# A change to a kernel

A Trainium2 kernel in Tile. Each change is traced through the code before it is run; then its result is given, and at the end why.

## The inputs

From the reference program:

~~~python
D_MODEL = 1024
BATCH = 1
SEQ = 256
DEPTH = 2
D_FF = 2816
FFN_RESIDUAL_SCALE = 0.5
EPS = 1e-6
BLOCK_Q = 128
A_WIDTH = 512
A_CONV = 3
B_WIDTH = 512
B_CONV = 31
C_HEADS = 4
C_QK_DIM = 64
C_V_DIM = 2 * C_QK_DIM
C_QK_WIDTH = C_HEADS * 2 * C_QK_DIM
C_V_WIDTH = C_HEADS * C_V_DIM
D_HEADS = 8
D_HEAD_DIM = 64
D_WIDTH = D_HEADS * D_HEAD_DIM
N_BRANCHES = 4
IN_SPLITS = (A_WIDTH, A_WIDTH, A_WIDTH,
             2 * B_WIDTH,
             C_QK_WIDTH, C_QK_WIDTH, C_V_WIDTH,
             D_WIDTH, D_WIDTH, D_WIDTH, D_HEADS,
             N_BRANCHES * D_MODEL)
IN_WIDTH = sum(IN_SPLITS)
GRID_W = 64
ROPE_THETA = 10000.0
HEAD_DIM = 64
BLOCK = 128
WINDOW = 128
A_HEADS = 6
A_KV_HEADS = 2
B_HEADS = 6
B_KV_HEADS = 2
C_NOPE = 64
C_ROPE = 32
C_V = 64
C_Q_RANK = 192
C_KV_RANK = 128
A_W = A_HEADS * HEAD_DIM
A_KV_W = A_KV_HEADS * HEAD_DIM
B_W = B_HEADS * HEAD_DIM
B_KV_W = B_KV_HEADS * HEAD_DIM
C_W = C_HEADS * C_V
MIX_W = A_W + B_W + C_W
IN_COLS = 2656
def setup_inputs(seed=0):
    out = dict(first_inputs(seed))
    for name, value in second_inputs(seed + 1).items():
        if name != "x":
            out[name + "_2"] = value
    return out
def setup_inputs(seed=0):
    import zlib
    import numpy as np
    out = dict(_drawn_inputs(seed))
    spreads = {}
    factors = {'b_conv_b': 2.764,
     'b_ln_b': 5.746,
     'c_lam_k2': 8.0,
     'norm_g_2': 8.0,
     'a_q_norm_2': 8.0,
     'a_k_norm_2': 8.0,
     'b_sink_2': 8.0,
     'c_q_norm_2': 8.0,
     'c_kv_norm_2': 8.0,
     'final_g_2': 2.676}
    for name, (base, spread) in spreads.items():
        noise = np.random.default_rng([zlib.crc32(name.encode()), seed]).standard_normal(out[name].shape)
        drawn = base * np.exp(spread * noise) if base else spread * noise
        out[name] = __import__('jax').numpy.asarray(drawn.astype(out[name].dtype))
    for name, factor in factors.items():
        out[name] = (out[name] * factor).astype(out[name].dtype)
    return out
~~~

## The kernel

This version passes the check below. Parts that the changes do not touch are left out, as marked.

~~~python
import math
import concourse.bass as bass
import concourse.tile as tile
from concourse import mybir
from concourse._compat import with_exitstack
F32 = mybir.dt.float32
F32R = mybir.dt.float32r
BF16 = mybir.dt.bfloat16
AF = mybir.ActivationFunctionType
ALU = mybir.AluOpType
AX = mybir.AxisListType
PSUM = bass.MemoryType.PSUM
P = 128
DM = 1024
SEQ = 256
NTB = SEQ // P
KD = DM // P
DFF = 2816
DEPTH = 2
EPS = 1e-6
NEG = -1.0e30
BIG = 3.0e38
SUB_COLS = 1024
N_RAW = 4
N_SUB = 8
RATE = 0.8
WINDOW = 4
BRANCHES = ["a", "d", "b", "c"]
GATE_OFF = {"a": 5640, "b": 5640 + DM, "c": 5640 + 2 * DM, "d": 5640 + 3 * DM}
FF_PANELS = [(i * 512, 512) for i in range(DFF // 512)]
FF_LAST = (DFF // 512 * 512, DFF % 512)
MIX_PANELS = {
    "ac": (512, 512), "ax": (1024, 512), "ab": (0, 512), "bg": (2048, 512), "ba": (1536, 512),
    "dv": (5120, 512), "dq": (4096, 512), "dk": (4608, 512), "cq": (2560, 512), "ck": (3072, 512), "cv": (3584, 512),
}
TWO_PANELS = {
    "c1": (2048, 352), "aqk": (0, 512), "avg": (512, 512), "cg": (2400, 256), "bqk": (1024, 512), "bvg": (1536, 512),
}
OUT_ORDER = [6, 7, 0, 1, 2, 3, 4, 5]
class Stream:
    def __init__(self, nc, raw_p, sub_p):
        self.nc, self.raw_p, self.sub_p = nc, raw_p, sub_p
        self.subs = []
        self.first = {}
        self.chunks = {}
        self.raw = {}
        self.pair = {}
        self.next_raw = 0
        self.next_sub = 0
        self.used = 0
        self.free = 0
    def plan(self, key, parts, chunks, order=None):
        n = sum(c for _, c in parts)
        order = order or list(range(chunks))
        ks = 1 if order != sorted(order) else max(1, min(chunks, SUB_COLS // n))
        self.first[key] = (len(self.subs), ks)
        self.chunks[key] = chunks
        for i in range(0, chunks, ks):
            self.subs.append((parts, order[i], min(ks, chunks - i), n))
    def _load(self, j):
        parts, k0, ks, n = self.subs[j]
        t = self.raw_p.tile([P, SUB_COLS], F32, tag="raw", name="raw")
        v = t[:, : ks * n].rearrange("p (k n) -> p k n", n=n)
        c = 0
        for src, m in parts:
            rows = src[k0 * P : (k0 + ks) * P, :]
            self.nc.sync.dma_start(out=v[:, :, c : c + m], in_=rows.rearrange("(k p) n -> p k n", p=P))
            c += m
        self.raw[j] = t
    def load(self, upto):
        while self.next_raw <= min(upto, len(self.subs) - 1):
            self._load(self.next_raw)
            self.next_raw += 1
    def _split(self):
        j = self.next_sub
        self.next_sub += 1
        self.load(j + N_RAW - 1)
        _, _, ks, n = self.subs[j]
        src = self.raw.pop(j)[:, : ks * n]
        hi = self.sub_p.tile([P, SUB_COLS], F32R, tag="whi", name="whi")
        lo = self.sub_p.tile([P, SUB_COLS], F32R, tag="wlo", name="wlo")
        self.nc.scalar.copy(hi[:, : ks * n], src)
        self.nc.vector.tensor_tensor(out=lo[:, : ks * n], in0=src, in1=hi[:, : ks * n].bitcast(F32), op=ALU.subtract)
        self.pair[j] = (hi, lo)
    def ahead(self):
        while self.next_sub < min(self.free + N_SUB, len(self.subs)):
            self._split()
        self.free = self.used
    def get(self, key, k):
        f, ks = self.first[key]
        j = f + k // ks
        while self.next_sub <= j:
            self._split()
        n = self.subs[j][3]
        hi, lo = self.pair[j]
        o = (k % ks) * n
        return hi[:, o : o + n], lo[:, o : o + n]
    def done(self, key, k):
        f, ks = self.first[key]
        j = f + k // ks
        if (k + 1) % ks == 0 or k + 1 == self.chunks[key]:
            assert j == self.used
            self.pair.pop(j)
            self.used = j + 1
@with_exitstack
def encoder_kernel(ctx, tc, I, C, out, upto=None):
    nc = tc.nc
    V, S, G, T = nc.vector, nc.scalar, nc.gpsimd, nc.tensor
    def pool(name, bufs, space=None):
        if space is None:
            return ctx.enter_context(tc.tile_pool(name=name, bufs=bufs))
        return ctx.enter_context(tc.tile_pool(name=name, bufs=bufs, space=space))
    W = Stream(nc, pool("raw", N_RAW), pool("sub", N_SUB))
# ... lines 114 to 128 left out
    def t2(nm, w=512, dt=F32):
        return t2_p.tile([P, w], dt, tag="t2", name=nm)
    def small(nm, w=1):
        return s_p.tile([P, w], F32, tag=nm, name=nm)
    def tb(t):
        return slice(t * P, (t + 1) * P)
    def acc_ps(nm):
        return ps_acc.tile([P, 512], F32, tag="acc", name=nm)
    def mm_ps():
        return ps_mm.tile([P, 512], F32, tag="mm", name="mm")
    nhalf = c_p.tile([P, 8], F32, name="nhalf")
    V.memset(nhalf, -0.5)
    ident = c_p.tile([P, P], F32, name="ident")
    h = [h_p.tile([P, DM], F32, name=f"h{t}") for t in range(NTB)]
    def cols(w, c0, n):
        return (w[:, c0 : c0 + n], n)
    def plan_ffn(l, w):
        g, u, d = I[f"ffn{w}_w_gate"][l], I[f"ffn{w}_w_up"][l], I[f"ffn{w}_w_down"][l]
        for i, (c0, n) in enumerate(FF_PANELS):
            W.plan((l, w, "g", i), [cols(g, c0, n)], KD)
            W.plan((l, w, "u", i), [cols(u, c0, n)], KD)
        W.plan((l, w, "gu"), [cols(g, *FF_LAST), cols(u, *FF_LAST)], KD)
        W.plan((l, w, "d"), [cols(d, 0, DM)], DFF // P)
    for l in range(DEPTH):
        plan_ffn(l, 1)
        for nm, (c0, n) in MIX_PANELS.items():
            W.plan((l, "m", nm), [cols(I["w_in"][l], c0, n)], KD)
        for b in BRANCHES:
            for i in range(2):
                W.plan((l, "m", "g" + b, i), [cols(I["w_in"][l], GATE_OFF[b] + 512 * i, 512)], KD)
                W.plan((l, "m", "o" + b, i), [cols(I[b + "_w_out"][l], 512 * i, 512)], 4)
        W.plan((l, "m", "wo"), [cols(I["w_o"][l], 0, DM)], KD)
        plan_ffn(l, 2)
    for l in range(DEPTH):
        for nm, (c0, n) in TWO_PANELS.items():
            W.plan((l, "s", nm), [cols(I["w_in_2"][l], c0, n)], KD)
        W.plan((l, "s", "wo"), [cols(I["w_out_2"][l], 0, DM)], KD, order=OUT_ORDER)
    clock = [0]
    later = []
    work = []
    filler = []
    purse = [0.0]
    ready = set()
    def defer(fn, d=3):
        later.append((clock[0] + d, fn))
    def step(q, w):
        try:
            cost, d = next(w[2])
            w[0] = clock[0] + d
            return cost
        except StopIteration:
            q.remove(w)
            return 0.0
    def start(name, gens):
        work.extend([0, name, g] for g in gens)
    def slot():
        clock[0] += 1
        W.ahead()
        due = [x for x in later if x[0] <= clock[0]]
        later[:] = [x for x in later if x[0] > clock[0]]
        for _, fn in due:
            fn()
        purse[0] = min(purse[0] + RATE, 2 * RATE)
        for w in list(work[:WINDOW]):
            if purse[0] > 0 and w[0] <= clock[0]:
                purse[0] -= step(work, w)
        while filler and purse[0] > 0:
            purse[0] -= step(filler, filler[0])
    def finish(name):
        for q in (filler, work):
            while True:
                mine = [w for w in q if w[1] == name][:WINDOW]
                if not mine:
                    break
                for w in mine:
                    step(q, w)
    def flush():
        while later:
            later.pop(0)[1]()
    def bcast(src, n, pl, tag):
        t = pl.tile([P, n], F32, tag=tag, name=tag)
        nc.sync.dma_start(out=t, in_=src.partition_broadcast(P))
        return t
    def rpow(ms, w=1, tag="rstd", n=1.0, more=None):
        m = small(tag + "m", w)
        if more is not None:
            V.tensor_scalar(out=m, in0=ms, scalar1=more, scalar2=EPS, op0=ALU.add, op1=ALU.add)
        else:
            V.tensor_scalar(out=m, in0=ms, scalar1=1.0 / n, scalar2=EPS, op0=ALU.mult, op1=ALU.add)
        r = small(tag, w)
        G.tensor_tensor(out=r, in0=m, in1=nhalf[:, :w], op=ALU.pow)
        return r
    def sumsq(src, w, scale=1.0, acc=None):
        j = t2("junk", DM, BF16)
        if acc is None:
            acc = small("ss")
        S.activation(j[:, :w], src, AF.Square, scale=scale, accum_out=acc)
        return acc
    def tr_ps():
        return ps_tr.tile([P, 512], F32, tag="tr", name="tr")
    def tr(p, src, n=4, w=P):
        for i in range(n):
            T.transpose(p[:w, i * P : (i + 1) * P], src[:, i * w : (i + 1) * w], ident)
    def c3(p, n):
        return p[:, : n * P].rearrange("p (c t) -> p c t", t=P)
    def heads(x, nh):
        return x.rearrange("p (h d) -> p h d", h=nh)
    def split_ps(p, hi, lo, scale=None):
        if scale is None:
            S.copy(hi, p)
            V.tensor_tensor(out=lo, in0=p, in1=hi.bitcast(F32), op=ALU.subtract)
        else:
            S.activation(hi, p, AF.Copy if isinstance(scale, float) else AF.Identity, scale=scale)
            V.scalar_tensor_tensor(out=lo, in0=p, scalar=scale, in1=hi.bitcast(F32), op0=ALU.mult, op1=ALU.subtract)
    def pair8(nm):
        return [b8_p.tile([P, KD, SEQ], F32R, tag="b8", name=nm + x) for x in "hl"] + [set()]
    def pair4(nm):
        t = b8_p.tile([P, 2, 4, SEQ], F32R, tag="b8", name=nm)
        return [t[:, 0], t[:, 1], set()]
    def to_T(src, X, t, c0=0, n=4, scale=None):
        p = tr_ps()
        tr(p, src, n)
        split_ps(c3(p, n), X[0][:, c0 : c0 + n, tb(t)], X[1][:, c0 : c0 + n, tb(t)], scale)
        X[2].update((c, t) for c in range(c0, c0 + n))
    def to_T32(src, dst, t):
        p = tr_ps()
        tr(p, src, 4)
        S.copy(dst[:, :, tb(t)], c3(p, 4))
    def start_norm(gvec):
        gB = bcast(gvec, DM, g_p, "g")
        X = pair8("u")
        rs = {}
        def go(t, d):
            x = x4_p.tile([P, DM], F32, tag="x4", name="xg")
            for i in range(2):
                sl = slice(i * 512, (i + 1) * 512)
                V.tensor_tensor(out=x[:, sl], in0=h[t][:, sl], in1=gB[:, sl], op=ALU.mult)
                fn = lambda sl=sl, i=i: to_T(x[:, sl], X, t, c0=4 * i)
                if d:
                    defer(fn, d + i)
                else:
                    fn()
            rs[t] = rpow(sumsq(h[t], DM, scale=1.0 / 32), tag=f"rs{t}")
        return X, rs, go
    def first_norm(gvec):
        g8 = c_p.tile([KD, P], F32, name="g8")
        nc.sync.dma_start(out=g8, in_=gvec.rearrange("(k p) -> k p", p=P))
        nc.sync.dma_start(out=ident, in_=C["ident"])
        gT = c_p.tile([P, KD], F32, name="gT")
        X = pair8("u")
        rs = {}
        def prep():
            p = tr_ps()
            T.transpose(p[:, 0:KD], g8, ident[:KD, :KD])
            V.tensor_copy(gT, p[:, 0:KD])
        def go(t):
            for c0 in (0, 4):
                p = tr_ps()
                tr(p, h[t][:, c0 * P : (c0 + 4) * P])
                for c in range(4):
                    k = c0 + c
                    split_ps(p[:, tb(c)], X[0][:, k, tb(t)], X[1][:, k, tb(t)], gT[:, k : k + 1])
                    X[2].add((k, t))
            rs[t] = rpow(sumsq(h[t], DM, scale=1.0 / 32), tag=f"rs{t}")
        return X, rs, prep, go
    def start_final():
        gB = bcast(I["final_g_2"], DM, g_p, "g")
        def go(t, d):
            x = x4_p.tile([P, DM], F32, tag="x4", name="xf")
            ms = []
            for i in range(2):
                sl = slice(i * 512, (i + 1) * 512)
                V.tensor_tensor(out=x[:, sl], in0=h[t][:, sl], in1=gB[:, sl], op=ALU.mult)
                ms.append(sumsq(h[t][:, sl], 512, scale=1.0 / 32, acc=small(f"ss{i}")))
            r = rpow(ms[0], tag="fin", more=ms[1])
            for i in range(2):
                sl = slice(i * 512, (i + 1) * 512)
                if i == 0:
                    S.activation(x[:, sl], x[:, sl], AF.Identity, scale=r)
                else:
                    V.tensor_scalar(out=x[:, sl], in0=x[:, sl], scalar1=r, scalar2=None, op0=ALU.mult)
                (nc.sync if i == 0 else nc.scalar).dma_start(out=out[0, tb(t), sl], in_=x[:, sl])
        return None, None, go
    def mm3(outs, X, xk, t, key, k, first, last, extra=None):
        wh, wl = W.get(key, k)
        assert (xk, t) in X[2]
        c = 0
        cuts = []
        for o in outs:
            cuts.append((o, wh[:, c : c + o.shape[-1]], wl[:, c : c + o.shape[-1]]))
            c += o.shape[-1]
        if extra:
            cuts.append((extra[0], extra[1][:, xk], extra[2][:, xk]))
        for o, a, b in cuts:
            T.matmul(o, lhsT=X[0][:, xk, tb(t)], rhs=a, start=first, stop=False)
            T.matmul(o, lhsT=X[0][:, xk, tb(t)], rhs=b, start=False, stop=False)
        for o, a, _ in cuts:
            T.matmul(o, lhsT=X[1][:, xk, tb(t)], rhs=a, start=False, stop=last)
        if t == NTB - 1:
            W.done(key, k)
    def block(key, X, n, t, evac, nk=KD, extra=None):
        p = mm_ps()
        if extra:
            p2 = tr_ps()[:, : extra[0].shape[-1]]
        for k in range(nk):
            mm3([p[:, :n]], X, k, t, key, k, k == 0, k == nk - 1, (p2, *extra) if extra else None)
            if k % 2 == 1 and k < nk - 1:
                slot()
        evac(t, (p, p2) if extra else p)
        slot()
    def panels(jobs, X, nk=KD):
        for t in range(NTB):
            for key, n, evac in jobs:
                block(key, X, n, t, evac, nk)
    def panel(key, X, n, evac, nk=KD, extra=None):
        for t in range(NTB):
            block(key, X, n, t, evac, nk, extra)
    def wide(key, XK, nk, tail):
        acc = [[acc_ps("acc") for _ in range(2)] for t in range(NTB)]
        for k in range(nk - tail):
            for t in range(NTB):
                X, xk = XK(k)
                mm3(acc[t], X, xk, t, key, k, k == 0, k == nk - 1)
                slot()
        for t in range(NTB):
            for k in range(nk - tail, nk):
                X, xk = XK(k)
                mm3(acc[t], X, xk, t, key, k, k == 0, k == nk - 1)
                if k < nk - 1:
                    slot()
            yield t, acc[t]
            slot()
    def post(acc, t, gB, scale):
        ms = [sumsq(acc[i], 512, scale=1.0 / 32, acc=small(f"ss{i}")) for i in range(2)]
        r = rpow(ms[0], tag="post", more=ms[1])
        x = x4_p.tile([P, DM], F32, tag="x4", name="xp")
        for i in range(2):
            sl = slice(i * 512, (i + 1) * 512)
            V.scalar_tensor_tensor(out=x[:, sl], in0=acc[i], scalar=r, in1=gB[:, sl], op0=ALU.mult, op1=ALU.mult)
            V.scalar_tensor_tensor(out=h[t][:, sl], in0=x[:, sl], scalar=scale, in1=h[t][:, sl], op0=ALU.mult, op1=ALU.add)
    def sandwich(key, XK, nk, tail, pg, scale, nxt):
        state = nxt()
        for t, acc in wide(key, XK, nk, tail):
            post(acc, t, pg, scale)
            if state:
                state[2](t, 5)
        return state
    def ffn(l, w, U, rs, nxt):
        pg = bcast(I[f"ffn{w}_post_g"][l], DM, g_p, "g")
        H = [pair8("ht") for _ in range(3)]
        jobs = []
        for i, (c0, n) in enumerate(FF_PANELS):
            sg = {}
            def ev_g(t, p, sg=sg):
                sg[t] = t2("sg")
                S.activation(sg[t], p, AF.Silu, scale=rs[t])
            def ev_u(t, p, sg=sg, i=i):
                x = t2("hx")
                V.scalar_tensor_tensor(out=x, in0=p, scalar=rs[t], in1=sg[t], op0=ALU.mult, op1=ALU.mult)
                defer(lambda: to_T(x, H[i // 2], t, c0=4 * (i % 2)))
            jobs += [((l, w, "g", i), n, ev_g), ((l, w, "u", i), n, ev_u)]
        def ev_gu(t, p):
            x = t2("sgu")
            S.activation(x[:, :256], p[:, :256], AF.Silu, scale=rs[t])
            V.scalar_tensor_tensor(out=x[:, 256:], in0=p[:, 256:], scalar=rs[t], in1=x[:, :256], op0=ALU.mult, op1=ALU.mult)
            defer(lambda: to_T(x[:, 256:], H[2], t, c0=4, n=2), 4)
        n0 = 0 if (l, w) == (0, 1) else 2
        panels(jobs[:n0], U)
        for k, n, ev in jobs[n0:]:
            panel(k, U, n, ev)
        panel((l, w, "gu"), U, 512, ev_gu)
        return sandwich((l, w, "d"), lambda k: (H[k // KD], k % KD), DFF // P, 6, pg, 0.5, nxt)
    def mixer(l, U, rs, tab, nxt):
        lam_init = 0.8 - 0.6 * math.exp(-0.3 * l)
        def key(*a):
            return (l, "m") + a
        def scaled(dst, p, t):
            S.activation(dst, p, AF.Identity, scale=rs[t])
        pg = bcast(I["mix_post_g"][l], DM, g_p, "g")
        fb = bcast(I["d_forget_b"][l], 8, l_p, "fb")
        sub_g = l_p.tile([P, 1], F32, tag="subg", name="subg")
        nlam = l_p.tile([P, 1], F32, tag="nlam", name="nlam")
        cw = l_p.tile([P, 4, 37], F32, tag="cw", name="cw")
        hrs = {}
        rows = t2("rows")
        r0 = 0
        for src, n in ((I["b_conv_w"][l], 31), (I["b_conv_b"][l : l + 1], 1), (I["b_ln_g"][l : l + 1], 1), (I["b_ln_b"][l : l + 1], 1), (I["a_conv_w"][l], 3)):
            nc.sync.dma_start(out=rows[r0 : r0 + n, :], in_=src)
            r0 += n
        nc.sync.dma_start(out=sub_g, in_=I["c_subln_g"][l].rearrange("(p o) -> p o", o=1))
        lv = t2("lamv", 256).rearrange("p (i d) -> p i d", i=4)
        for i, nm in enumerate(("q1", "k1", "q2", "k2")):
            nc.sync.dma_start(out=lv[:, i, :], in_=I["c_lam_" + nm][l].partition_broadcast(P))
        def vectors():
            p = tr_ps()
            for c in range(4):
                T.transpose(p[:, c * P : c * P + 37], rows[:37, c * P : (c + 1) * P], ident[:37, :37])
            V.tensor_copy(cw, c3(p, 4)[:, :, 0:37])
            for t in range(NTB):
                hrs[t] = small(f"hrs{t}")
                V.tensor_scalar(out=hrs[t], in0=rs[t], scalar1=0.5, scalar2=None, op0=ALU.mult)
            V.tensor_scalar(out=sub_g, in0=sub_g, scalar1=1.0 - lam_init, scalar2=None, op0=ALU.mult)
            lj = t2("lamj", 64)
            ls2 = small("lams", 2)
            for i in range(2):
                V.tensor_tensor_reduce(lj, lv[:, 2 * i, :], lv[:, 2 * i + 1, :], 1.0, 0.0, ALU.mult, ALU.add, ls2[:, i : i + 1])
            return ls2
        st = {}
        yp = y_p.tile([P, 4, SEQ + 2], F32, tag="y", name="yp")
        G.memset(yp[:, :, 0:2], 0.0)
        def ev_ac(t, p):
            st["ac", t] = t2("ac")
            scaled(st["ac", t], p, t)
        def to_y(x, y, o, t):
            q = tr_ps()
            tr(q, x)
            S.copy(y[:, :, o + t * P : o + (t + 1) * P], c3(q, 4))
        def ev_ax(t, p):
            x = t2("pa")
            V.scalar_tensor_tensor(out=x, in0=p, scalar=rs[t], in1=st.pop(("ac", t)), op0=ALU.mult, op1=ALU.mult)
            defer(lambda: to_y(x, yp, 2, t))
        ca = x4_p.tile([P, 4, SEQ], F32, tag="x4", name="ca")
        def conv_a():
            for c in range(4):
                V.tensor_scalar(out=ca[:, c], in0=yp[:, c, 0:SEQ], scalar1=cw[:, c, 34:35], scalar2=None, op0=ALU.mult)
                for j in (1, 2):
                    V.scalar_tensor_tensor(out=ca[:, c], in0=yp[:, c, j : j + SEQ], scalar=cw[:, c, 34 + j : 35 + j], in1=ca[:, c], op0=ALU.mult, op1=ALU.add)
                yield 0.8, 0
        OT = {}
        def ev_ab(t, p):
            x = t2("ab")
            scaled(x, p, t)
            def fn():
                if t == 0:
                    finish("conv_a")
                    OT["a"] = pair4("at")
                q = tr_ps()
                tr(q, x)
                f = c3(t2("af"), 4)
                V.tensor_tensor(out=f, in0=c3(q, 4), in1=ca[:, :, tb(t)], op=ALU.mult)
                hi, lo = OT["a"][0][:, :, tb(t)], OT["a"][1][:, :, tb(t)]
                S.copy(hi, f)
                V.tensor_tensor(out=lo, in0=f, in1=hi.bitcast(F32), op=ALU.subtract)
                OT["a"][2].update((c, t) for c in range(4))
            defer(fn)
        panels([(key("ac"), 512, ev_ac), (key("ax"), 512, ev_ax)], U)
        ls2 = vectors()
        slot()
        start("conv_a", [conv_a()])
        panel(key("ab"), U, 512, ev_ab)
        slot()
        yb = y_p.tile([P, 4, SEQ + 30], F32, tag="y", name="yb")
        G.memset(yb[:, :, 0:30], 0.0)
        def ev_bg(t, p):
            st["bg", t] = t2("bg")
            S.activation(st["bg", t], p, AF.Sigmoid, scale=rs[t])
        def ev_ba(t, p):
            x = t2("ba")
            V.scalar_tensor_tensor(out=x, in0=p, scalar=rs[t], in1=st.pop(("bg", t)), op0=ALU.mult, op1=ALU.mult)
            defer(lambda: to_y(x, yb, 30, t))
        panel(key("bg"), U, 512, ev_bg)
        panel(key("ba"), U, 512, ev_ba)
        def conv_b():
            cb = x4_p.tile([P, 4, SEQ], F32, tag="x4", name="cb")
            for c in range(4):
                V.tensor_scalar(out=cb[:, c], in0=yb[:, c, 0:SEQ], scalar1=cw[:, c, 0:1], scalar2=cw[:, c, 31:32], op0=ALU.mult, op1=ALU.add)
                for j in range(1, 31):
                    V.scalar_tensor_tensor(out=cb[:, c], in0=yb[:, c, j : j + SEQ], scalar=cw[:, c, j : j + 1], in1=cb[:, c], op0=ALU.mult, op1=ALU.add)
                    yield 0.33, 0
            start("b", [norm_b(cb, t) for t in range(NTB)])
        def norm_b(cb, t):
            p = tr_ps()
            for c in range(4):
                T.transpose(p[:, c * P : (c + 1) * P], cb[:, c, tb(t)], ident)
            bs = small("bst", 6)
            V.bn_stats(out=bs, in_=p)
            mv = small("bmv", 2)
            V.bn_aggr(out=mv, in_=bs)
            r = rpow(mv[:, 1:2], tag="ln")
            x = t2("lnx")
            V.tensor_scalar(out=x, in0=p, scalar1=mv[:, 0:1], scalar2=r, op0=ALU.subtract, op1=ALU.mult)
            yield 1.4, 4
            q = tr_ps()
            tr(q, x)
            v = t2("lnv")
            for c in range(4):
                V.tensor_scalar(out=v[:, tb(c)], in0=q[:, tb(c)], scalar1=cw[:, c, 32:33], scalar2=cw[:, c, 33:34], op0=ALU.mult, op1=ALU.add)
            th = t2("lnt")
            S.activation(th, v, AF.Tanh, scale=0.5)
            if "b" not in OT:
                OT["b"] = pair4("bt")
            yield 0.8, 1
            V.scalar_tensor_tensor(out=v, in0=th, scalar=1.0, in1=v, op0=ALU.add, op1=ALU.mult)
            split_ps(c3(v, 4), OT["b"][0][:, :, tb(t)], OT["b"][1][:, :, tb(t)], 0.5)
            OT["b"][2].update((c, t) for c in range(4))
            yield 1.2, 1
        dcv = b8_p.tile([P, 2, NTB, 512], F32, tag="b8", name="dcv")
        dqk = b8_p.tile([P, 2, 4, SEQ], F32, tag="b8", name="dqk")
        T8 = b8_p.tile([P, 8, SEQ], F32, tag="b8", name="T8")
        diag = tab["mask"].unsqueeze(1).to_broadcast([P, 8, P])
        z8 = {}
        wf32 = l_p.tile([P, KD, 8], F32, tag="wf32", name="wf32")
        nc.sync.dma_start(out=wf32, in_=I["w_in"][l][:, 5632:5640].rearrange("(k p) n -> p k n", p=P))
        wf = l_p.tile([P, 2, KD, 8], F32R, tag="wf", name="wf")
        S.copy(wf[:, 0], wf32)
        V.tensor_tensor(out=wf[:, 1], in0=wf32, in1=wf[:, 0].bitcast(F32), op=ALU.subtract)
        def ev_dv(t, pp):
# ... lines 536 to 542 left out
            if t == 1:
# ... lines 544 to 546 left out
                V.tensor_scalar(out=nlam, in0=nlam, scalar1=-lam_init, scalar2=None, op0=ALU.add)
                for i in range(NTB):
                    S.activation(z8[i][1], z8[i][1], AF.Exp, scale=-1.0)
                for i in range(NTB):
                    z, lg = z8[i]
                    S.activation(lg, lg, AF.Ln, bias=1.0)
                    V.scalar_tensor_tensor(out=z, in0=z, scalar=0.0, in1=lg, op0=ALU.min, op1=ALU.subtract)
                defer(cums, 6)
        def cums():
            pc = tr_ps()
            T.matmul(pc[:8, 0:SEQ], lhsT=z8[0][0], rhs=tab["tri"], start=True, stop=False)
            T.matmul(pc[:8, P:SEQ], lhsT=z8[1][0], rhs=tab["tri"][:, 0:P], start=False, stop=True)
            c8 = t2("c8")
            S.activation(c8[:8, 0:SEQ], pc[:8, 0:SEQ], AF.Copy, scale=-8.0)
            scr = dram_p.tile([8, SEQ], F32, tag="scr", name="scr")
            nc.gpsimd.dma_start(out=scr, in_=c8[:8, 0:SEQ])
            nc.gpsimd.dma_start(out=T8, in_=scr.rearrange("h t -> (h t)").partition_broadcast(P).rearrange("p (h t) -> p h t", h=8))
            G.tensor_tensor(out=T8[:, :, P:SEQ], in0=T8[:, :, P:SEQ], in1=diag, op=ALU.add)
            defer(lambda: have.update(("T8", t) for t in range(NTB)), 6)
        have = set()
        def ev_T(dst, nm):
            def ev(t, p):
                x = t2("qk")
                scaled(x, p, t)
                def fn():
                    to_T32(x, dst, t)
                    have.add((nm, t))
                defer(fn)
            return ev
        def wait(*names):
            while not {(n, t) for n in names for t in range(NTB)} <= have:
                yield 0.0, 1
        panel(key("dv"), U, 512, ev_dv, extra=(wf[:, 0], wf[:, 1]))
        filler.append([0, "b", conv_b()])
        panel(key("dq"), U, 512, ev_T(dqk[:, 0], "dq"))
        panel(key("dk"), U, 512, ev_T(dqk[:, 1], "dk"))
        def logits(qk, pairs, qb, nk):
            L = [heads(acc_ps("L"), 2) for _ in range(2)]
            for j, c in enumerate(pairs):
                for i in range(2):
                    pr = slice(64 * i, 64 * i + 64)
                    T.matmul(L[i][:, j, :nk], lhsT=qk[pr, 0, c, tb(qb)], rhs=qk[pr, 1, c, 0:nk], start=True, stop=True)
            return L
        def soft(L, bias, e, nm, sm):
            V.tensor_tensor_reduce(e, L, bias, -0.125, BIG, ALU.add, ALU.min, nm)
            S.activation(e, e, AF.Exp, scale=-1.0, bias=nm, accum_out=sm)
        def attn_d(qb, cg, sh):
            yield from wait("dq", "dk", "T8")
            yield 0.0, 1
            nb = qb + 1
            nk = P * nb
            if cg == 0:
                if qb == 0:
                    G.tensor_tensor(out=T8[:, :, 0:P], in0=T8[:, :, 0:P], in1=diag, op=ALU.add)
                sh["sm"] = small(f"dsm{qb}", 8)
            sm = sh["sm"]
            L = logits(dqk, (cg, cg + 1), qb, nk)
            nm = small("dnm", 4)
            es = [heads(t2("de"), 2) for _ in range(2)]
            for j in range(2):
                for i in range(2):
                    hh = 2 * (cg + j) + i
                    soft(L[i][:, j, :nk], T8[:, hh, :nk], es[j][:, i, :nk], nm[:, 2 * j + i : 2 * j + i + 1], sm[:, hh : hh + 1])
            yield 0.7 * nb, 3
            eTs = []
            for j in range(2):
                pt = tr_ps()
                for i in range(2):
                    for kb in range(nb):
                        T.transpose(pt[:, tb(i * nb + kb)], es[j][:, i, tb(kb)], ident)
                eT = t2("det")
                S.copy(eT[:, : 2 * nk], pt[:, : 2 * nk])
                eTs.append(eT)
                yield 0.0, 1
            yield 0.0, 1
            if cg == 0:
                sh["o"] = acc_ps("do")
            o = sh["o"]
            for j in range(2):
                for i in range(2):
                    hh = 2 * (cg + j) + i
                    v = slice(hh * 64, (hh + 1) * 64)
                    for kb in range(nb):
                        T.matmul(o[:, v], lhsT=eTs[j][:, tb(i * nb + kb)], rhs=dcv[:, 0, kb, v], start=kb == 0, stop=kb == nb - 1)
            if cg == 0:
                return
            r = small("drs", 8)
            V.reciprocal(out=r, in_=sm)
            x = t2("dx")
            V.tensor_tensor(out=heads(x, 8), in0=heads(o, 8), in1=r.unsqueeze(2).to_broadcast([P, 8, 64]), op=ALU.mult)
            yield 0.7, 2
            if "d" not in OT:
                OT["d"] = pair4("dt")
            to_T(x, OT["d"], qb)
            yield 0.6, 1
        for qb in (1, 0):
            sh = {}
            start("d", [attn_d(qb, cg, sh) for cg in (0, 2)])
        cqk = b8_p.tile([P, 2, 4, SEQ], F32, tag="b8", name="cqk")
        panel(key("cq"), U, 512, ev_T(cqk[:, 0], "cq"))
        panel(key("ck"), U, 512, ev_T(cqk[:, 1], "ck"))
        def attn_c(qb, h0, sh):
            yield from wait("cq", "ck")
            yield 0.0, 1
            nb = qb + 1
            nk = P * nb
            L = logits(cqk, (h0, h0 + 1), qb, nk)
# ... lines 654 to 656 left out
            for j in range(2):
                for i in range(2):
                    n = slice(2 * j + i, 2 * j + i + 1)
                    soft(L[i][:, j, :nk], tab["alibi"][:, h0 + j, SEQ - nk :], es[j][:, i, :nk], nm[:, n], sm[:, n])
            yield 0.7 * nb, 1
            r = small("crs", 4)
            V.reciprocal(out=r, in_=sm)
            V.tensor_scalar(out=r[:, 1:4:2], in0=r[:, 1:4:2], scalar1=nlam, scalar2=None, op0=ALU.mult)
            for j in range(2):
                e = es[j]
                V.tensor_scalar(out=e[:, 0, :nk], in0=e[:, 0, :nk], scalar1=r[:, 2 * j : 2 * j + 1], scalar2=None, op0=ALU.mult)
                V.scalar_tensor_tensor(out=e[:, 0, :nk], in0=e[:, 1, :nk], scalar=r[:, 2 * j + 1 : 2 * j + 2], in1=e[:, 0, :nk], op0=ALU.mult, op1=ALU.add)
            yield 0.3 + 0.54 * nb, 2
            pt = tr_ps()
            for j in range(2):
# ... lines 672 to 674 left out
            S.copy(eT[:, : 2 * nk], pt[:, : 2 * nk])
            yield from wait("cv")
            yield 0.0, 2
            if h0 == 0:
                sh["o", qb] = acc_ps("co")
            o = sh["o", qb]
            for j in range(2):
                hs = tb(h0 + j)
                for kb in range(nb):
                    T.matmul(o[:, hs], lhsT=eT[:, tb(j * nb + kb)], rhs=dcv[:, 1, kb, hs], start=kb == 0, stop=kb == nb - 1)
            if h0 == 0:
                return
# ... lines 687 to 691 left out
            V.tensor_tensor(out=c3(x, 4), in0=c3(o, 4), in1=r.unsqueeze(2).to_broadcast([P, 4, P]), op=ALU.mult)
            yield 0.7, 3
            if "c" not in OT:
                OT["c"] = pair4("ct")
            to_T(x, OT["c"], qb, scale=sub_g)
            yield 0.6, 1
        sh_c = {}
        start("c", [attn_c(qb, h0, sh_c) for qb in range(2) for h0 in (0, 2)])
        def ev_cv(t, p):
            scaled(dcv[:, 1, t, :], p, t)
            have.add(("cv", t))
        panel(key("cv"), U, 512, ev_cv)
        M = None
        MT = None
        for b in BRANCHES:
            for i in range(2):
                sl = slice(512 * i, 512 * (i + 1))
                gt = {}
                def ev_gate(t, p):
                    gt[t] = t2("gate")
                    S.activation(gt[t], p, AF.Tanh, scale=hrs[t])
                def ev_out(t, p):
                    m = M[:, t, sl]
                    if b == BRANCHES[0]:
                        V.scalar_tensor_tensor(out=m, in0=gt[t], scalar=1.0, in1=p, op0=ALU.add, op1=ALU.mult)
                    else:
                        V.scalar_tensor_tensor(out=gt[t], in0=gt[t], scalar=1.0, in1=p, op0=ALU.add, op1=ALU.mult)
                        (V if b == BRANCHES[-1] else G).tensor_tensor(out=m, in0=m, in1=gt[t], op=ALU.add)
                    if b == BRANCHES[-1]:
                        defer(lambda m=m, i=i: to_T(m, MT, t, c0=4 * i, scale=0.5), 3)
                panel(key("g" + b, i), U, 512, ev_gate)
                if i == 0:
                    finish(b)
                if b == BRANCHES[0] and i == 0:
                    M = b8_p.tile([P, NTB, DM], F32, tag="b8", name="merged")
                if b == BRANCHES[-1] and i == 0:
                    MT = pair8("mt")
                panel(key("o" + b, i), OT[b], 512, ev_out, nk=4)
        return sandwich(key("wo"), lambda k: (MT, k), KD, 6, pg, 1.0, nxt)
    def second(l, U, rs, tab, nxt):
        def key(*a):
            return (l, "s") + a
        def scaled(dst, p, t):
            S.activation(dst, p, AF.Identity, scale=rs[t])
        lt = g_p.tile([P, DM], F32, tag="g", name="ltab")
        cg = lt[:, 0:256].rearrange("p (t i d) -> p t i d", t=NTB, i=2)
        sg = lt[:, 256:512].rearrange("p (t i d) -> p t i d", t=NTB, i=2)
        gqk = lt[:, 512:640].rearrange("p (i d) -> p i d", i=2)
        gc = lt[:, 640:960]
# ... lines 741 to 744 left out
        sk = l_p.tile([P, 6], F32, tag="sk", name="sk")
        nsk = l_p.tile([P, 6], F32, tag="nsk", name="nsk")
        nc.sync.dma_start(out=sk, in_=I["b_sink_2"][l].partition_broadcast(P))
        wu = y_p.tile([P, 1280], F32, tag="y", name="wu")
# ... lines 749 to 751 left out
        G.tensor_scalar(out=nsk, in0=sk, scalar1=-1.0, scalar2=None, op0=ALU.mult)
        for t in range(NTB):
            for i in range(2):
                G.tensor_tensor(out=cg[:, t, i], in0=tab["ax_cos"][:, t], in1=gqk[:, i], op=ALU.mult)
                gv = gqk[:, i].rearrange("p (g s w) -> p g s w", g=2, s=2)
                tv = tab["ax_sin"][:, t].rearrange("p (g s w) -> p g s w", g=2, s=2)
# ... lines 758 to 778 left out
        qk_s = [b8_p.tile([P, 8, SEQ], F32R, tag="b8", name="qks") for _ in range(2)]
        k_lo = [t2_p.tile([P, 2, SEQ], F32R, tag="t2", name="klo") for _ in range(2)]
        c_T = b8_p.tile([P, 2, 4, SEQ], F32, tag="b8", name="cT")
        vv = v_p.tile([P, NTB, 512], F32, tag="vv", name="vv")
        gg = b8_p.tile([P, NTB, DM], F32, tag="b8", name="gg")
        have = set()
        def ev_c1(t, p):
# ... lines 786 to 793 left out
            def up():
                q = tr_ps()
                T.transpose(q[:, 0:P], n[:, 0:P], ident)
                T.transpose(q[:64, P : 2 * P], n[:, P:192], ident)
                T.transpose(q[:, 2 * P : 3 * P], n[:, 192:320], ident)
                nT = t2("nT")
                V.tensor_copy(nT[:64, 0 : 3 * P], q[:64, 0 : 3 * P])
                V.tensor_copy(nT[64:P, 0:P], q[64:P, 0:P])
                V.tensor_copy(nT[64:P, 2 * P : 3 * P], q[64:P, 2 * P : 3 * P])
                defer(lambda: up2(nT), 3)
            def up2(nT):
                qp, kp = acc_ps("qp"), acc_ps("kp")
# ... lines 806 to 814 left out
                rope(kt[:, :, 64:96], heads(z[:, 320:352], 1), tab["ml_cos"][:, t], tab["ml_sin"][:, t], 1, 1)
                defer(lambda: fin(qt, kt), 5)
            def fin(qt, kt):
                for i, x in enumerate((qt, kt)):
                    q = tr_ps()
                    for hh in range(4):
                        T.transpose(q[:96, tb(hh)], x[:, hh, :], ident)
                    S.copy(c_T[:96, i, :, tb(t)], c3(q, 4)[:96])
                have.add(("c", t))
            defer(up, 6)
        def stack(p, qs, kl, t):
            A, B = slice(0, 64), slice(64, P)
            for g, (r, o) in enumerate(((A, B), (B, A))):
                S.copy(qs[r, 4 * g : 4 * g + 4, tb(t)], p[r])
                S.copy(qs[o, 4 * g + 3, tb(t)], p[r, 3])
                hi = qs[r, 4 * g : 4 * g + 4, tb(t)].bitcast(F32)
                V.tensor_tensor(out=qs[o, 4 * g : 4 * g + 3, tb(t)], in0=p[r, 0:3], in1=hi[:, 0:3], op=ALU.subtract)
                for x in (r, o):
                    V.tensor_tensor(out=kl[x, g, tb(t)], in0=p[r, 3], in1=hi[:, 3], op=ALU.subtract)
        def ev_qk(i):
            def ev(t, p):
                z = t2("zq")
                scaled(z, p, t)
                if i == 0:
# ... lines 839 to 843 left out
                    V.tensor_tensor(out=heads(z, 8), in0=heads(z, 8), in1=r.unsqueeze(2).to_broadcast([P, 8, 64]), op=ALU.mult)
                    tq, tk = (cg[:, t, 0], sg[:, t, 0]), (cg[:, t, 1], sg[:, t, 1])
                else:
                    tq = tk = (tab["r1_cos"][:, t], tab["r1_sin"][:, t])
# ... lines 848 to 851 left out
                def fin():
                    p = tr_ps()
                    tr(p, d, 4)
                    stack(c3(p, 4), qk_s[i], k_lo[i], t)
                    have.add(("ab"[i], t))
                defer(fin, 8 if i == 0 else 6)
            return ev
        def gate(t, p, o, n):
            th = t2("th")
            S.activation(th[:, :n], p, AF.Tanh, scale=hrs[t])
            V.scalar_tensor_tensor(out=gg[:, t, o : o + n], in0=th[:, :n], scalar=1.0, in1=p, op0=ALU.add, op1=ALU.mult)
        def ev_vg(i):
            def ev(t, p):
                scaled(vv[:, t, P * i : P * (i + 1)], p[:, 0:P], t)
                gate(t, p[:, P:512], 384 * i, 384)
                have.add(("ab"[i] + "v", t))
            return ev
        def ev_cg(t, p):
            gate(t, p[:, :256], 768, 256)
            have.add(("cv", t))
        O = []
        def attn(nm_, qb, banks, nh, sh, qk, scale, c0, vsl, mask=None, sink=False):
            while not {(nm_, 0), (nm_, 1)} <= have:
                yield 0.0, 1
            yield 0.0, 1
            if "sm" not in sh:
                sh["sm"] = small(nm_ + "sm", nh)
                sh["nm"] = small(nm_ + "nm", nh)
            sm, nm = sh["sm"], sh["nm"]
            L = [heads(acc_ps("L"), 2) for _ in banks]
            es = [heads(t2("e"), 2) for _ in banks]
            for i in range(len(banks[0])):
                for b in range(len(banks)):
                    q, ks = qk(banks[b][i])
                    for n, k in enumerate(ks):
                        T.matmul(L[b][:, i], lhsT=q[:, tb(qb)], rhs=k, start=n == 0, stop=n == len(ks) - 1)
            for b, hh in enumerate(banks):
                hs = slice(hh[0], hh[-1] + 1)
                if mask is None:
                    V.tensor_reduce(out=nm[:, hs], in_=L[b][:, : len(hh)], axis=AX.X, op=ALU.max, negate=True)
                    V.tensor_scalar(out=nm[:, hs], in0=nm[:, hs], scalar1=scale, scalar2=None, op0=ALU.mult)
                for i, x in enumerate(hh):
                    if mask is not None:
                        V.tensor_tensor_reduce(es[b][:, i], L[b][:, i], mask[:, qb], -scale, BIG, ALU.add, ALU.min, nm[:, x : x + 1])
                if sink:
                    V.tensor_tensor(out=nm[:, hs], in0=nm[:, hs], in1=nsk[:, hs], op=ALU.min)
                for i, x in enumerate(hh):
                    src, sc = (L[b][:, i], scale) if mask is None else (es[b][:, i], -1.0)
                    S.activation(es[b][:, i], src, AF.Exp, scale=sc, bias=nm[:, x : x + 1], accum_out=sm[:, x : x + 1])
            yield 0.7 * len(banks), 3
            eTs = []
            for b, hh in enumerate(banks):
# ... lines 904 to 909 left out
                V.tensor_copy(eT[:, : 2 * n * P], pt[:, : 2 * n * P])
                eTs.append(eT)
                yield 0.6, 1
            yield 0.0, 1
            while not {(nm_ + "v", 0), (nm_ + "v", 1)} <= have:
                yield 0.0, 1
            if "o" not in sh:
                sh["o"] = acc_ps("o")
# ... lines 918 to 936 left out
            V.tensor_tensor(out=heads(x[:, :n], nh), in0=heads(o[:, :n], nh), in1=r.unsqueeze(2).to_broadcast([P, nh, 64]), op=ALU.mult)
            V.scalar_tensor_tensor(out=x[:, :n], in0=x[:, :n], scalar=hrs[qb], in1=gg[:, qb, c0 * P : c0 * P + n], op0=ALU.mult, op1=ALU.mult)
            yield 1.2, 3
            if not O:
                O.extend(pair8("o"))
            to_T(x, O, qb, c0=c0, n=n // P)
            yield 0.6, 1
        def ab_qk(i):
            def qk(hh):
                g, j = divmod(hh, 3)
                return qk_s[i][:, 4 * g + j, :], (qk_s[i][:, 4 * g + 3, :], k_lo[i][:, g, :])
            return qk
        SIX = ([[0, 1]], [[2, 3]], [[4, 5]])
        def branch(nm_, groups, *a, **k):
            nh = sum(len(b) for g in groups for b in g)
            for qb in range(2):
                sh = {}
                start(nm_, [attn(nm_, qb, g, nh, sh, *a, **k) for g in groups])
        panels([(key("c1"), 352, ev_c1), (key("aqk"), 512, ev_qk(0))], U)
        branch("c", ([[0, 1]], [[2, 3]]), lambda hh: (c_T[:96, 0, hh, :], (c_T[:96, 1, hh, :],)), 96.0**-0.5, 6, lambda hh: 256 + 64 * hh)
        branch("a", SIX, ab_qk(0), 0.125, 0, lambda hh: 64 * (hh // 3))
        panel(key("avg"), U, 512, ev_vg(0))
        panel(key("cg"), U, 256, ev_cg)
        panel(key("bqk"), U, 512, ev_qk(1))
        branch("b", SIX, ab_qk(1), 0.125, 3, lambda hh: P + 64 * (hh // 3), mask=tab["win"], sink=True)
        panel(key("bvg"), U, 512, ev_vg(1))
        finish("c")
# ... lines 964 to 966 left out
        def outs(t, n0, n1):
            if n0 == 0:
                accs[t] = [mm_ps() if t == 0 else acc_ps("acc") for _ in range(2)]
            for n in range(n0, n1):
                mm3(accs[t], O, OUT_ORDER[n], t, key("wo"), n, n == 0, n == KD - 1)
                slot()
        for t in range(NTB):
            outs(t, 0, 5)
        finish("b")
        for t in range(NTB):
            if l == DEPTH - 1 and t == NTB - 1:
                for i in range(2):
                    for n in range(5, KD):
                        wh, wl = W.get(key("wo"), n)
                        k, sl = OUT_ORDER[n], slice(512 * i, 512 * (i + 1))
                        assert (k, t) in O[2]
                        T.matmul(accs[t][i], lhsT=O[0][:, k, tb(t)], rhs=wh[:, sl], start=False, stop=False)
                        T.matmul(accs[t][i], lhsT=O[0][:, k, tb(t)], rhs=wl[:, sl], start=False, stop=False)
                        T.matmul(accs[t][i], lhsT=O[1][:, k, tb(t)], rhs=wh[:, sl], start=False, stop=n == KD - 1)
                for n in range(5, KD):
                    W.done(key("wo"), n)
            else:
                outs(t, 5, KD)
            for i in range(2):
                sl = slice(512 * i, 512 * (i + 1))
                V.tensor_tensor(out=h[t][:, sl], in0=h[t][:, sl], in1=accs[t][i], op=ALU.add)
            if state:
                state[2](t, 3)
        return state
    def store():
        for t in range(NTB):
            nc.sync.dma_start(out=out[0, tb(t), :], in_=h[t])
    def tables(names, nm):
        ct = ct_p.tile([P, 1408], F32, tag="ctab", name=nm)
        o = 0
        for t_, k, n in names:
            tab[t_] = ct[:, o : o + k * n]
            nc.sync.dma_start(out=tab[t_], in_=C[t_])
            if k > 1:
                tab[t_] = tab[t_].rearrange("p (k n) -> p k n", k=k)
            o += k * n
    tab = {}
    def norm_of(nm, l):
        return lambda: start_norm(I[nm][l])
    stages = []
    for l in range(DEPTH):
# ... lines 1013 to 1056 left out
    def rope(pos, dim):
        inv = f(10000.0) ** (-np.arange(0, dim, 2, dtype=f) / f(dim))
        ang = pos.astype(f)[:, None] * inv[None, :].astype(f)
        c, s = np.cos(ang.astype(f)), np.sin(ang.astype(f))
        return np.concatenate([c, c], 1).astype(f), np.concatenate([-s, s], 1).astype(f)
    def lay(a):
        return np.ascontiguousarray(a.reshape(NTB, P, -1).transpose(1, 0, 2).reshape(P, -1)).astype(f)
# ... lines 1064 to 1073 left out
def kernel(**inputs):
# ... lines 1075 to 1081 left out
    def dram(name, a):
        a = _np.ascontiguousarray(a)
        arrays[name] = a
        return nc.dram_tensor(name, a.shape, _mybir.dt.from_np(a.dtype), kind="ExternalInput").ap()
# ... lines 1086 to 1088 left out
    out = nc.dram_tensor("out_0_dram", shape, _mybir.dt.from_np(_np.dtype("float32")), kind="ExternalOutput").ap()
# ... lines 1090 to 1094 left out
~~~

## The check

Each version is built for the chip and then run in the instruction-level simulator with its race detector on. The run must end, and the outputs must be finite and agree with the reference within bounds. A version can fail by a data race, a semaphore race, a deadlock, NaN or inf, wrong values, a read of memory that it has not written, or a refusal by the build. The simulator fills memory that was never written with NaN and refuses most reads of bytes that still belong to an earlier tile. Tile gives a tile its slot at its first write; tiles of one tag take their slots in the order in which the code first writes them, while other ready work may be reordered; a deadlock over slots is found when the kernel is built.

## Change 1, to the kernel above

~~~diff
--- before.py
+++ after.py
@@ -24,7 +24,7 @@
 N_RAW = 4
 N_SUB = 8
 RATE = 0.8
-WINDOW = 4
+WINDOW = 8
 BRANCHES = ["a", "d", "b", "c"]
 GATE_OFF = {"a": 5640, "b": 5640 + DM, "c": 5640 + 2 * DM, "d": 5640 + 3 * DM}
 FF_PANELS = [(i * 512, 512) for i in range(DFF // 512)]
@@ -169,7 +169,7 @@
     filler = []
     purse = [0.0]
     ready = set()
-    def defer(fn, d=3):
+    def defer(fn, d=4):
         later.append((clock[0] + d, fn))
     def step(q, w):
         try:
@@ -263,7 +263,9 @@
             for i in range(2):
                 sl = slice(i * 512, (i + 1) * 512)
                 V.tensor_tensor(out=x[:, sl], in0=h[t][:, sl], in1=gB[:, sl], op=ALU.mult)
-                fn = lambda sl=sl, i=i: to_T(x[:, sl], X, t, c0=4 * i)
+                def fn(sl=sl, i=i):
+                    with tc.high_priority():
+                        to_T(x[:, sl], X, t, c0=4 * i)
                 if d:
                     defer(fn, d + i)
                 else:
@@ -596,8 +598,6 @@
             nb = qb + 1
             nk = P * nb
             if cg == 0:
-                if qb == 0:
-                    G.tensor_tensor(out=T8[:, :, 0:P], in0=T8[:, :, 0:P], in1=diag, op=ALU.add)
                 sh["sm"] = small(f"dsm{qb}", 8)
             sm = sh["sm"]
             L = logits(dqk, (cg, cg + 1), qb, nk)
@@ -607,6 +607,9 @@
                 for i in range(2):
                     hh = 2 * (cg + j) + i
                     soft(L[i][:, j, :nk], T8[:, hh, :nk], es[j][:, i, :nk], nm[:, 2 * j + i : 2 * j + i + 1], sm[:, hh : hh + 1])
+            if qb == 1:
+                hs = slice(2 * cg, 2 * cg + 4)
+                G.tensor_tensor(out=T8[:, hs, 0:P], in0=T8[:, hs, 0:P], in1=diag[:, 0:4], op=ALU.add)
             yield 0.7 * nb, 3
             eTs = []
             for j in range(2):
~~~

### Trace

1. The diff, hunk by hunk.
   - `WINDOW = 4` becomes 8: how many generators `slot` and `finish` step, hence the interleaving of `acc`, `tr` and `t2` tiles.
   - `defer(fn, d=3)` becomes `d=4`: every deferral without an explicit delay. These are `to_y` for `yp` and `yb`, `fn` in `ev_ab`, `to_T` in `ev_u`, and `fn` in `ev_T`.
   - `start_norm`: the lambda becomes a `def` with `tc.high_priority()` around `to_T`; it touches the `tr` tag and X.
   - `attn_d`: the add of `diag` to `T8[:, :, 0:P]` at qb 0 is removed.
   - `attn_d`: an add of `diag[:, 0:4]` to `T8[:, hs, 0:P]` at qb 1, after the `soft` calls, is added.

2. WINDOW and the `acc` banks. `wide` keeps four `acc` tiles open, `outs(0, ...)` opens two `mm` tiles, and `block` with `extra` holds a `tr` tile while deferred work takes another. With eight banks in PSUM, that gives acc 4, mm 2, tr 2.
   Could more `o` tiles be open, leaving no bank for `L`? Generators of one branch yield the same delays and are stepped in list order with one purse, so a later one never passes an earlier one. The qb that is started first therefore reaches its last group no later than the next qb's first group. In the mixer a `do`, a `co` and two `L` make four. In `second` the printed part gives one `o` per branch and one `L`. Some consuming lines of `attn` are left out; nothing printed gives a fifth tile.
   The size of the `t2` pool is left out, so its total cannot be formed.

3. The mask move. Work order is (qb 1, cg 0), (qb 1, cg 2), (qb 0, cg 0), (qb 0, cg 2). At cg 0, `hh = 2 * (cg + j) + i` gives heads 0 to 3 and `hs` is 0:4; at cg 2 they are 4 to 7 and 4:8. Shapes are [P, 4, P] on both sides, in SBUF, on GpSimd, which is legal.
   Does qb 0 read heads 0 to 3 before the add? By the ordering in step 2, the heavy step of (qb 0, cg 0) comes after that of (qb 1, cg 0), which now contains the add, and the cg 2 pair likewise. The qb 1 reads of `T8[:, hh, :nk]` come before the add in the same step. Tile orders the reads, the add and the later reads by access. This closes.

4. The `start_norm` closure. `sl` and `i` are bound as defaults, and `x`, `X`, `t` belong to one call of `go`. `defer(fn, d + i)` receives each function object separately. Priority reorders only ready work, and data dependencies remain. Nothing fails here.

5. The default delay, in `ffn`. `ev_u` at clock c is due at c+4. The end-of-block slot is c+1, and the next block has slots c+2, c+3, c+4 at k = 1, 3, 5. The last u panel is followed by `gu` (eight slots), so H[2] chunks 0 to 3 are recorded before `wide` reaches k = 16. The `gu` deferral was already 4. This closes.

6. The default delay, in `ev_T`. The gates `wait("dq", "dk", "T8")` and `wait("cq", "ck")` test `have`, whose dq, dk, cq and ck entries are added by the deferred function itself. A later `have` only moves the generator later. This closes.

7. The default delay, in `ev_ax`. Its line is `defer(lambda: to_y(x, yp, 2, t))`, and `to_y` writes `y[:, :, o + t * P : o + (t + 1) * P]`: columns 2 to 129 for t = 0 and 130 to 257 for t = 1. The memset writes columns 0 and 1 only.
   Question: does a `have` gate hold `conv_a` back until the t = 1 write? `conv_a` contains no `wait`; its first statement reads `yp[:, c, 0:SEQ]` with c = 0.
   By hand, the last block of `panels` is ax at t = 1, with its evac at clock c:
   - before the change, `to_y` is due at c+3; after it, at c+4;
   - the block's closing `slot()` makes the clock c+1;
   - `vectors()`, then the explicit `slot()`, makes it c+2;
   - `start("conv_a", [conv_a()])` appends an entry with clock 0;
   - `panel(key("ab"), ...)`, t = 0: the slot at k = 1 makes it c+3.

8. Slot c+3 in detail. `due` takes entries with `x[0] <= clock[0]`. Formerly c+3 qualified, so `to_y` ran before the work loop of the same slot. Now c+4 does not qualify. The loop `for w in list(work[:WINDOW])` then reaches `conv_a`: its clock 0 is at most c+3.
   Could the purse hold it back? Each slot adds 0.8 up to 1.6, and in layer 0 no printed line has started other work or filler before this point, so the purse is 1.6. The generator is stepped.

9. What the step reads. `V.tensor_scalar` reads `yp[:, 0, 0:256]`; the taps j = 1 and 2 read up to column 257. Columns 130 to 257 of chunk 0 have no writer in the traced program yet. Tile derives dependencies from instructions already traced, so it makes the later `S.copy` a write after this read, not a producer for it. No semaphore can repair that order.
   `yp` is the first tile of tag `y` in the printed layer-0 mixer code, so those bytes hold no value of this tile: never written, or left by an earlier tile if an omitted stage came before.

10. Other places with the same default. `yb` is read by `conv_b`, which enters `filler` only after the whole dv panel, at least eight slots later; safe. `ev_ab` at t = 0 calls `finish("conv_a")` one slot later than before; harmless. The chunks of OT["a"] are used many panels later.

11. Weighing. The mask move and the priority block close, and the wider window gives no failure in the printed lines. The one-slot delay puts the first step of `conv_a` ahead of the t = 1 `to_y` on every schedule, because it is fixed by trace order. The forecast is a read of unwritten columns of `yp` in the first mixer; if that read were let through, NaN in the conv result would follow.

Verdict before the run: it reads memory that it has not written, or goes out of bounds (chance of passing: 4 in 100).

### Result

The version read memory that it had not written, or went out of bounds.

~~~text
RuntimeError: Attempt to read data for sbuf tensor yp_1678 (id: 308) accessed memory that's partially uninitialized
~~~

## Trying a fix

Steps 7 to 9 found it: `yp_1678` in the message is `yp`, and "partially uninitialized" fits columns 130 to 257. `conv_a` must start at least one slot later; an initial yield supplies that and keeps the default delay of 4. No other printed `defer` needs the same repair.

~~~diff
--- before.py
+++ after.py
@@ -452,4 +452,5 @@
         ca = x4_p.tile([P, 4, SEQ], F32, tag="x4", name="ca")
         def conv_a():
+            yield 0.0, 1
             for c in range(4):
                 V.tensor_scalar(out=ca[:, c], in0=yp[:, c, 0:SEQ], scalar1=cw[:, c, 34:35], scalar2=None, op0=ALU.mult)
~~~

The first step, at slot c+3 at the earliest, now only yields. The next comes no earlier than c+4, where `slot` runs the due `to_y` before the work loop. `finish("conv_a")` in `ev_ab` is due at c+9, also after that write. No tile is added. The remaining risk is a fault that the stop at `yp` hid: the wider window may overfill `t2` or the `small` tags, whose pool sizes are left out. Chance of passing: 83 in 100.

The patched version passed the check.

The run confirms that one more slot puts the t = 1 `to_y` ahead of `conv_a`'s first read; the patched version was not run on a chip. The patch cures the fault and keeps the delay of 4, at the price of a later `conv_a`. It is a count, not a gate: a longer default would break it. "`conv_a` must start at least one slot later" is too strong: an explicit 3 in `ev_ax` would restore the order.

## Why change 1 failed

The rule is Tile's, which builds dependencies from the accesses traced so far: a read traced before its writer gets no dependency on it. With d=3 the copy was due at c+3, and `slot` runs the due functions before the work loop, so the passing kernel was protected by that order alone.

A chip would be harmed too: by the traced order the convolution takes whatever bytes the slot holds. This is not run.

The trace in hindsight. The forecast was right, and steps 7 to 9 decided it. One slip is in step 4: `X` belongs to the call of `start_norm` and is shared by its calls of `go`; only `x` and `t` belong to one call of `go`. Nothing rests on it, since each call writes the columns of its own `t`. The patched version leaves `WINDOW = 8`, the priority block and the moved mask add untouched, and passed with them together; none was run alone. The bank split in step 2 is inferred from the tiles open at once, which already fill the eight banks, since the pool lines are left out.

To carry over. When a default delay in a hand-written scheduler changes, recount for every deferred writer the slot at which it is traced against the slot of the first read by each reader that has no readiness gate.
